# A change to a kernel

A Trainium2 kernel in raw Bass. Each change is traced through the code before it is run; then its result is given, and at the end why.

## The inputs

From the reference program:

~~~python
D_MODEL = 1024
BATCH = 1
SEQ = 256
DEPTH = 2
CHUNK = 64
N_META = 16
Q_BLOCK = 128
N_A = max(1, DEPTH // 2)
N_B = DEPTH - N_A
N_HEADS = 8
A_HEAD_DIM = D_MODEL // N_HEADS
A_KV_HEADS = 2
IDX_HEADS = 8
IDX_DIM = 64
TOPK_MAX = 256
A_Q = N_HEADS * A_HEAD_DIM
A_KV = A_KV_HEADS * A_HEAD_DIM
A_IDXQ = IDX_HEADS * IDX_DIM
A_SPLITS = [A_Q, A_Q + A_KV, A_Q + 2 * A_KV, A_Q + 2 * A_KV + A_IDXQ,
            A_Q + 2 * A_KV + A_IDXQ + IDX_DIM]
A_IN = A_Q + 2 * A_KV + A_IDXQ + IDX_DIM + IDX_HEADS
B_HEAD_DIM = D_MODEL // (2 * N_HEADS)
B_V_DIM = 2 * B_HEAD_DIM
B_Q = 2 * N_HEADS * B_HEAD_DIM
B_KV = 2 * N_HEADS * B_HEAD_DIM + N_HEADS * B_V_DIM
REL_BUCKETS = 32
REL_MAX_DIST = 128
D_FF = 2816
CONV_W = 3
EPS = 1e-6
NEG_INF = -1e30
FAR_CHUNK = 1 << 30
N_A_2 = DEPTH // 2
N_B_2 = DEPTH - N_A_2
GMLP_BLOCK = 128
GATE_DIM = 2 * D_MODEL
A_GROUPS = 8
A_GROUP_DIM = GATE_DIM // A_GROUPS
B_HEADS = 8
QK_NOPE = 128
QK_ROPE = 64
V_HEAD = 128
Q_LORA = 384
KV_LORA = 256
def setup_inputs(seed=0):
    out = dict(first_inputs(seed))
    for name, value in second_inputs(seed + 1).items():
        if name != "x":
            out[name + "_2"] = value
    return out
def setup_inputs(seed=0):
    import zlib
    import numpy as np
    out = dict(_drawn_inputs(seed))
    spreads = {}
    factors = {'qn_a': 3.452,
     'kn_a': 3.548,
     'lam_q1': 8.0,
     'conv_b': 4.437,
     'a_ln_v_g_2': 6.651,
     'a_ln_v_b_2': 8.0,
     'b_q_norm_g_2': 8.0,
     'kv_src_norm_g_2': 5.405,
     'kv_a_norm_g_2': 4.799}
    for name, (base, spread) in spreads.items():
        noise = np.random.default_rng([zlib.crc32(name.encode()), seed]).standard_normal(out[name].shape)
        drawn = base * np.exp(spread * noise) if base else spread * noise
        out[name] = __import__('jax').numpy.asarray(drawn.astype(out[name].dtype))
    for name, factor in factors.items():
        out[name] = (out[name] * factor).astype(out[name].dtype)
    return out
~~~

## The kernel

This version passes the check below. Parts that the changes do not touch are left out, as marked.

~~~python
import numpy as np
import concourse.bass as bass
from concourse import mybir
from contextlib import ExitStack
F32 = mybir.dt.float32
F32R = mybir.dt.float32r
I32 = mybir.dt.int32
ALU = mybir.AluOpType
ACT = mybir.ActivationFunctionType
AX = mybir.AxisListType
P = 128
D = 1024
DT = D // P
META = 16
T = META + 256
TOK = {"A": (META, META + P), "B": (META + P, T), "M": (0, META)}
TT = {"A": 0, "B": 1, "M": 2}
H = 8
# ... lines 19 to 21 left out
UPT = 2 * FT
# ... lines 23 to 28 left out
EPS = 1e-6
NEG = -1e30
TAKEN = -3e38
R = 4
# ... lines 33 to 41 stand in the diff
                  ("conv_b", 2 * UPT), ("norm_mix_g", 16), ("norm_mlp_g", 16), ("kv_src_g", 8),
# ... lines 43 to 53 left out
STAGES = [Stage("in", 18), Stage("wo_a", 8, loop=True), Stage("up0", UPT, loop=True, peel=True),
# ... lines 55 to 60 left out
          Stage("wo_c", 8, loop=True), Stage("mlp1", F2T, loop=True, peel=True),
# ... lines 62 to 68 stand in the diff
    _t += _s.tiles
NBLOCKS = _n
# ... lines 71 to 86 left out
def build(nc, x, meta, table, w_in_a, w_o_a, w_kv_b, w_q_b, w_o_b, w_up, w_down, a_w_in, a_w_s,
          a_b_s, a_w_out, b_w_q_a, b_w_q_b, b_w_o, kv_w_a, kv_w_b, mlp_w1, mlp_w2, positions,
          vecs, lams, consts, onehot, out):
    with ExitStack() as ctx:
        def sb(name, shape, dt=F32):
            return ctx.enter_context(nc.sbuf_tensor(name, shape, dt))
        def sem(name):
            return ctx.enter_context(nc.semaphore(name))
# ... lines 95 to 97 left out
        xh, xl = split_x[:, 0, :, :], split_x[:, 1, :, :]
        wide_h, wide_l = split_w[:, 0, :], split_w[:, 1, :]
        w_raw = sb("w_raw", [P, R, 1024])
# ... lines 101 to 107 stand in the diff
        ones = sb("ones", [P, P])
        neg_half = sb("neg_half", [P, 48])
        acc, sq_t = sb("acc", [P, T]), sb("sq_t", [P, T])
        rb = sb("rb", [P, T])
        small = sb("small", [P, 390])
# ... lines 113 to 124 stand in the diff
        aoh, aol = wide(wide_h, 2176, 8, T), wide(wide_l, 2176, 8, T)
# ... lines 126 to 133 left out
        NORMS = 9
        ms_all, rn_all, em_all = cols(3 * NORMS), cols(3 * NORMS), cols(3 * NORMS)
        def rcol(inst, tt, what=None):
            return (rn_all if what is None else what)[:, 3 * inst + tt:3 * inst + tt + 1]
# ... lines 138 to 144 left out
        S = {k: sem(k) for k in (
            "x_loaded consts_loaded params_loaded table_loaded lam_loaded rel_stored skew_loaded "
            "params2_loaded pos_loaded hi_ready lo_ready block_done tile_read x_turned "
            "x_hi x_lo squares stat_sums mean_sq rnorm rb_sums rb_ready "
            "dve_step pool_step setup_dve rel_sums lam_prod lam_sums lam_exp lam_ready "
            "out_turned out_copied out_stored").split()}
        raw_loaded = [sem(f"raw_loaded{i}") for i in range(R)]
        steps = {"dve": 0, "pool": 0}
        def done(eng, ins, which):
            steps[which] += 1
            ins.then_inc(S[which + "_step"], 1)
            eng.wait_ge(S[which + "_step"], steps[which])
# ... lines 157 to 223 left out
        def vcol(name, i, per, off):
            return vec[:, col(i, per, VC[name] + off)]
        def ring(off, n, width=T):
            return scr[:, off:off + n * width].rearrange("p (n t) -> p n t", n=n)
        u_ring, c_ring = ring(0, 4), ring(1088, 4)
        qi, ki, wi = ring(0, 4), None, None
        qi = vbuf[:, 0:1088].rearrange("p (n t) -> p n t", n=4)
# ... lines 231 to 237 stand in the diff
        on_b = vbuf[:, 0:2048].rearrange("p (t h c) -> p t h c", t=2, h=8)
        vv = vbuf[:, 0:4096].rearrange("p (t c) -> p t c", t=2)
        qk_flat = qk[:, :, :].rearrange("p n t -> p (n t)")
# ... lines 241 to 251 left out
        c_sq = scr[:, 1280:2560].rearrange("p (n t) -> p n t", n=5)
        lg = scr[:, 0:1632].rearrange("p (r m t) -> p r m t", r=LR, m=2)
# ... lines 254 to 260 stand in the diff
        fkv = cols(2)
# ... lines 262 to 271 left out
        (wi_turned, idx_relu, rel_read, idx_sc, a_sq, a_ssq, v_turned, fk_ready, v_read, fk_spread,
         kn_ready, b_sq, b_ssq, vb_read, vb_turned, fkb_ready, kb_ready, fkb_spread, ob_scaled,
         ob_hi, ob_lo, ob_turned, ob_fac, ws_turned, ws_ready, ws_summed, v_normed, sv_read, sv_done,
         gp_gelu, gp_prod, gp_hi, gp_lo, c_ssq, c_sqd, c_hi, c_lo, kp_copied, swapped, fkv_ready,
# ... lines 276 to 281 stand in the diff
        def fac(buf, r, tt):
# ... lines 283 to 285 left out
        att_sems = [sem("att_" + k) for k in (
# ... lines 287 to 303 left out
        def half_heads(att, buf, r0, tt=None):
# ... lines 305 to 313 left out
        def att_done(eng, att):
            if att.name == "b":
                eng.wait_ge(ob_lo, 5)
            else:
# ... lines 318 to 329 stand in the diff
        META_TP = {"a": stream[3], "b": stream[1]}
        bias_a = {"A": vbuf[:, 0:8 * 144].rearrange("p (h x) -> p h x", h=8),
                  "B": vbuf[:, 2944:2944 + 8 * T].rearrange("p (h x) -> p h x", h=8)}
        def sweep(eng, s, group, peel=None, straight=False):
# ... lines 334 to 371 left out
        def _(pe):
# ... lines 373 to 384 left out
                pe.wait_ge(S["tile_read"], at(i, 4 * s.tpg, s.t0 + g * s.tpg + k - R + 1))
# ... lines 386 to 404 left out
            def from_x(s, t0=0):
                base = SPLITS[s.name]
                def ready(k):
                    pe.wait_ge(S["x_lo"], base + k + 1)
# ... lines 409 to 411 left out
            def from_xb(s, t0=0):
                def ready(k):
                    pe.wait_ge(S["x_lo"], SPLITS[s.name] + k + 1)
                return dict(mh=lambda k: xbh[:, k, t0:T], ml=lambda k: xbl[:, k, t0:T], t0=t0,
                            ready=ready, nk=DT)
            def from_heads(att, t0=0):
# ... lines 418 to 420 left out
                both = (lambda k: ao[:, :, k, t0:T]) if att.name == "c" else None
# ... lines 422 to 428 stand in the diff
                    ins = pe.matmul(misc[3][:, TT[tt]:TT[tt] + 1], acc[:, lo:lo + P], ones[:, 0:1],
                                    start=True, stop=True)
                ins.then_inc(S["stat_sums"], 1)
# ... lines 432 to 439 left out
            def rb_sums(inst, t0):
                pe.wait_ge(S["rnorm"], inst + 1)
# ... lines 442 to 454 left out
            def logits(att, q_of, u):
# ... lines 456 to 465 left out
                else:
                    pairs = q_of(hh, 0)
# ... lines 468 to 475 stand in the diff
                if v >= 2:
# ... lines 477 to 482 left out
            def outputs(att, v_of, v, dst):
                hh, qt = att.units[v]
# ... lines 485 to 491 stand in the diff
                    ins = pe.matmul(dst, a, c, start=x_ == 0, stop=x_ == len(bls) - 1)
                ins.then_inc(att.pv, 1)
            def attention(att, q_of, v_of, after_first=None):
                n = len(att.units)
                own_meta = att.name != "c"
                logits(att, q_of, 0)
# ... lines 498 to 512 stand in the diff
                        if v >= 4 and v % 2 == 0:
# ... lines 514 to 588 left out
            for bk in TP_BANK:
                for x_ in range(1, 3):
                    pe.transpose(bk[:, P * x_:P * (x_ + 1)], ident, ident)
# ... lines 592 to 610 stand in the diff
                          start=True, stop=True).then_inc(S["lam_sums"], 1)
            s = ST["in"]
            qk_a = lambda hh, m: [(qk[:, hh, :], qk[:, 8 + hh // 4, :])]
# ... lines 614 to 625 stand in the diff
                    for q, tt in enumerate("AB"):
# ... lines 627 to 649 stand in the diff
                        for tt in "ABM":
                            lo, hi = TOK[tt]
# ... lines 652 to 660 stand in the diff
                if g >= 11:
                    k = g - 11
                    pe.wait_ge(a_sq, 2 + k + 1)
# ... lines 664 to 667 left out
            def last_squares_a():
                pe.wait_ge(a_sq, 10)
                head_squares(7, 9 % 4, False, a_ssq, misc[3])
                pe.wait_ge(S["tile_read"], ST["in"].t0 + 18)
# ... lines 672 to 699 left out
                pe.wait_ge(S["tile_read"], ST["kvb"].t0 + 8 + g + 1)
# ... lines 701 to 751 left out
                pe.wait_ge(S["tile_read"], ST["qb"].t0 + 8)
# ... lines 753 to 813 left out
            pe.wait_ge(S["tile_read"], s.t0)
# ... lines 815 to 896 left out
                    pe.wait_ge(S["tile_read"], s.t0 + j + 1)
# ... lines 898 to 905 left out
            pe.wait_ge(S["tile_read"], s.t0 + 12)
# ... lines 907 to 914 left out
                pe.wait_ge(S["tile_read"], ST["mlpd1"].t0 + 8)
# ... lines 916 to 925 left out
        def _(act):
# ... lines 927 to 941 left out
            def read(s, i, g, k=0):
                act.wait_ge(S["tile_read"], at(i, 4 * s.tpg, s.t0 + g * s.tpg + k + 1))
# ... lines 944 to 951 left out
                    act.wait_ge(S["tile_read"], s.t0)
# ... lines 953 to 964 left out
            def turned(att, v):
# ... lines 966 to 969 left out
                act.activation(pt[:, v % 2, 0:nb, :], TP_BANK[v % 2][:, 0:P * nb],
                               ACT.Copy).then_inc(att.pt, 1)
# ... lines 972 to 977 left out
            def meta_turned(att):
                act.wait_ge(att.mt, att.meta + 1)
                act.activation(pt_m[0:META, :, :],
                               META_TP[att.name][0:META, 0:P].rearrange("p (h t) -> p h t", h=8),
                               ACT.Copy).then_inc(att.mpt, 1)
            def attention(att):
                n = len(att.units)
                own_meta = att.name != "c"
                for u in range(-2, n + 1):
                    if 0 <= u < n:
# ... lines 988 to 998 stand in the diff
                                       ACT.Copy).then_inc(att.mo0, 1)
                    if u >= 2 and u % 2 == 0:
# ... lines 1001 to 1004 left out
                        act.activation(aoh[:, hh:hh + 2, lo:hi],
                                       PV_BANK[w % 2][:, 0:2 * P]
                                       .rearrange("p (h t) -> p h t", h=2),
                                       ACT.Copy).then_inc(att.oh, 1)
            def attention_b(att):
                n = len(att.units)
                for u in range(n + 3):
                    if u >= 3:
# ... lines 1013 to 1018 left out
                        act.activation(acc[:, 0:P], PV_BANK[v % 2][:, 0:P], ACT.Square,
                                       scale=ri[:, 2 * v:2 * v + 1],
                                       accum_out=osq[:, k:k + 1]).then_inc(att.oh, 1)
# ... lines 1022 to 1034 left out
            act.dma_start(onehot_sb[0:32, :], onehot).then_inc(S["table_loaded"], 16)
            act.dma_start(table_sb[0:32, :], table).then_inc(S["table_loaded"], 16)
            act.dma_start(lam_sb[0:64, :], lams).then_inc(S["lam_loaded"], 16)
            act.wait_ge(S["setup_dve"], 1)
# ... lines 1039 to 1074 stand in the diff
            def up(layer):
                c0 = CONV_OUT[layer]
                def conv(s, i, g):
# ... lines 1078 to 1083 left out
                    act.activation(c_ring[:, g, c0:T], u_ring[:, g, c0:T], ACT.Identity,
                                   scale=vcol("conv_w", i, 4, o + 2 * UPT + g),
# ... lines 1086 to 1129 left out
                                   scale=rcol(4, q)).then_inc(S["tile_read"], 1)
# ... lines 1131 to 1172 left out
            act.wait_ge(S["tile_read"], ST["vb"].t0)
# ... lines 1174 to 1179 left out
                                   scale=fkv[:, q:q + 1]).then_inc(S["tile_read"], 1)
# ... lines 1181 to 1187 left out
                       .then_inc(S["tile_read"], 1)
# ... lines 1189 to 1209 left out
        def _(pool):
# ... lines 1211 to 1213 left out
            def norm(inst, t0):
                n = 2 if t0 else 3
                rsqrt(rn_all[:, 3 * inst:3 * inst + n], ms_all[:, 3 * inst:3 * inst + n], n,
                      S["mean_sq"], inst + 1, S["rnorm"])
            def token_squares(name, t0):
                base = 0 if name == "x" else ST[name].t0
                for m in range(DT):
                    pool.wait_ge(S["tile_read"], base + m + 1)
                    if m == 0:
                        done(pool, pool.tensor_tensor(acc[:, t0:T], h[:, m, t0:T], h[:, m, t0:T],
                                                      ALU.mult), "pool")
                    else:
                        done(pool, pool.tensor_tensor(sq_t[:, t0:T], h[:, m, t0:T], h[:, m, t0:T],
                                                      ALU.mult), "pool")
                        ins = pool.tensor_tensor(acc[:, t0:T], acc[:, t0:T], sq_t[:, t0:T], ALU.add)
                        if m < DT - 1:
                            done(pool, ins, "pool")
                        else:
                            ins.then_inc(S["squares"], 1)
# ... lines 1233 to 1246 left out
                    pool.tensor_copy(high, gated).then_inc(ffn["hi"], 1)
# ... lines 1248 to 1254 left out
                    pool.wait_ge(S["tile_read"], at(i, 4, s.t0 + g + 1))
# ... lines 1256 to 1283 left out
            def masked_bias(qt, half):
                q, hi = TT[qt], TOK[qt][1]
                o = P if qt == "A" else 0
# ... lines 1287 to 1299 stand in the diff
                pool.wait_ge(S["tile_read"], ST["qb"].t0 + min(2 * (hh // 2) + 2, 8))
                if u >= 2:
                    pool.wait_ge(att_b.qk, att_b.base + u - 1)
# ... lines 1303 to 1307 left out
            def output_factors(k):
                f = facs(of, 0, 8, TT["AMB"[k]])
                rsqrt(f, f, 8, ob_sum, k + 1, ob_fac)
# ... lines 1311 to 1330 stand in the diff
            pool.wait_ge(roots_ready, 1)
# ... lines 1332 to 1380 left out
        def _(dve):
# ... lines 1382 to 1401 left out
            def made(s, i, g):
                dve.wait_ge(S["block_done"], at(i, 4 * s.bpg, s.n0 + (g + 1) * s.bpg))
            def out_of(s, g, k=0):
                return stream[(s.t0 + g * s.tpg + k) % R]
# ... lines 1406 to 1412 stand in the diff
                   .then_inc(S["mean_sq"], 1)
# ... lines 1414 to 1416 left out
            def norm_row(inst, t0):
                dve.wait_ge(S["rb_sums"], inst + 1)
                dve.tensor_copy(rb[:, t0:T], misc[3][:, t0:T]).then_inc(S["rb_ready"], 1)
                own("rb_ready", inst + 1)
            def norm(name, t0):
                mean_squares(NORM[name], t0)
                norm_row(NORM[name], t0)
# ... lines 1424 to 1434 left out
                       .then_inc(S["tile_read"], 1)
# ... lines 1436 to 1475 left out
            def softmax_mix(att, v):
# ... lines 1477 to 1483 left out
                dve.scalar_tensor_tensor(p0, lg[:, v % LR, 1, lo:hi], w2, p0,
                                         ALU.mult, ALU.add).then_inc(att.p, 1)
            def attention(att, score_of, beside):
                n = len(att.units)
                own_meta = att.name != "c"
                for u in range(n + 4):
                    if own_meta and u in (4, 8):
                        dve.wait_ge(fq_ready, att.fq + 1 + u // 4)
                    if u < n:
# ... lines 1493 to 1501 stand in the diff
                        w = (u - 5) // 2
# ... lines 1503 to 1547 left out
            def meta_probs(att):
# ... lines 1549 to 1562 left out
                if att.maps == 2:
                    done(dve, ins, "dve")
# ... lines 1565 to 1598 stand in the diff
                   .then_inc(S["lam_ready"], 1)
                dve.scalar_tensor_tensor(gqk[:, 0:1], vcol("qn_a", None, 0, 0), -1.0,
                                         vcol("kn_a", None, 0, 0), ALU.mult, ALU.mult)
                dve.scalar_tensor_tensor(gqk[:, 1:2], vcol("qn_b", None, 0, 0), -1.0,
                                         vcol("kn_b", None, 0, 0), ALU.mult, ALU.mult)
                done(dve, dve.tensor_scalar(gsub, vcol("subln_b", None, 0, 0), 1.0 - lam_init, None,
                                            ALU.mult), "dve")
            def topk():
                for q in range(2):
                    hi = TOK["AB"[q]][1]
                    sc = score[:, q, 0:hi]
# ... lines 1610 to 1637 left out
            def scaled_eps(inst, mul):
# ... lines 1639 to 1668 stand in the diff
                        r1 = rcol(0, q)
# ... lines 1670 to 1689 stand in the diff
                    head_factors(fk_a, 0, 2, 8, 1.0 / 128, fk_sum)
# ... lines 1691 to 1732 stand in the diff
                                      aoh[:, :, 0:META].bitcast(F32), ALU.subtract)\
                       .then_inc(att_a.mo, 1)
            def score_a(hh, qt, banks, dst, negated_top, lo, hi):
                dve.wait_ge(bias_ready, 2 * TT[qt] + 1 + hh // 4)
                return dve.tensor_tensor_reduce(out=dst[:, 0, :], in0=banks[0][:, lo:hi],
                                                in1=bias_a[qt][:, hh, :],
                                                scale=fac(fq_a, hh, TT[qt]), scalar=3e38,
# ... lines 1740 to 1751 left out
                       .then_inc(S["tile_read"], 1)
# ... lines 1753 to 1785 left out
                dve.tensor_copy(dst, out_of(s, g)[:, 0:T]).then_inc(S["tile_read"], 1)
# ... lines 1787 to 1801 left out
                   .then_inc(S["tile_read"], 1)
# ... lines 1803 to 1890 left out
                dve.wait_ge(S["tile_read"], s.t0 + 2 * (g + 1))
# ... lines 1892 to 1935 left out
                                  ALU.mult).then_inc(S["tile_read"], 1)
# ... lines 1937 to 1976 left out
                       .then_inc(S["tile_read"], 1)
# ... lines 1978 to 1991 left out
                    dve.tensor_copy(c_raw[:, g, :], bk).then_inc(S["tile_read"], 1)
# ... lines 1993 to 1995 left out
                    dve.sem_inc(S["tile_read"], 1)
# ... lines 1997 to 2010 left out
                   .then_inc(S["tile_read"], 1)
# ... lines 2012 to 2033 left out
                                      fkb[:, 0:256], ALU.mult).then_inc(S["tile_read"], 1)
# ... lines 2035 to 2104 left out
    arrays.update(vecs=vecs, lams=lams, consts=consts, onehot=onehot)
# ... lines 2106 to 2119 left out
~~~

## The check

Each version is built for the chip and then run in the instruction-level simulator with its race detector on. The run must end, and the outputs must be finite and agree with the reference within bounds. A version can fail by a data race, a semaphore race, a deadlock, NaN or inf, wrong values, a read of memory that it has not written, or a refusal by the build. The simulator fills memory that was never written with NaN and refuses most reads of bytes that still belong to an earlier tile.

## Change 1, to the kernel above

~~~diff
--- before.py
+++ after.py
@@ -33,9 +33,9 @@
 LR = 3
 LOOK = 3
 REL0 = T - 1
-RELS = 528
-SKW = T + P
-SKEW_ROW = 8 * RELS + P
+RELS = T + P
+SHIFTS = 16
+SHIFT_ROW = 8 * RELS + SHIFTS
 _at, VC = 0, {}
 for _name, _n in (("ln_attn_g", 16), ("ln_ffn_g", 16), ("kv_norm_g", 8), ("qn_a", 1), ("kn_a", 1),
                   ("qn_b", 1), ("kn_b", 1), ("subln_b", 1), ("conv_w", 2 * CONV * UPT),
@@ -62,7 +62,7 @@
           Stage("mlpd1", 8, 4, loop=True)]
 ST = {s.name: s for s in STAGES}
 WIDTH = {"gv": 512, "kvn": 512, "vb": 512}
-_n, _t = 0, 8
+_n, _t = 0, 4
 for _s in STAGES:
     _s.n0, _s.t0 = _n, _t
     _n += _s.blocks
@@ -101,7 +101,7 @@
         w_hi, w_lo = sb("w_hi", [P, R, 1024], F32R), sb("w_lo", [P, R, 1024], F32R)
         qk = sb("qk", [P, 16, T])
         vbuf = sb("vbuf", [P, 5248])
-        skew = sb("skew", [P, 8 * SKW])
+        skew = sb("skew", [P, 3200])
         scr = sb("scr", [P, 2560])
         vec = sb("vec", [P, NV])
         cst = sb("cst", [P, NCONST])
@@ -113,12 +113,13 @@
         bank = [ctx.enter_context(nc.psum_tensor(f"bank{i}", [P, 512], F32)) for i in range(8)]
         stream, misc = bank[:4], bank[4:]
         rel_rows = nc.dram_tensor("rel_rows", (8 * RELS,), F32, kind="Internal").ap()
-        rel_skewed = nc.dram_tensor("rel_skewed", (P * (SKEW_ROW + 1),), F32, kind="Internal").ap()
+        rel_shifted = nc.dram_tensor("rel_shifted", (SHIFTS * (SHIFT_ROW + 1),), F32,
+                                     kind="Internal").ap()
         ident = cst[:, C_ID:C_ID + P]
         swap = cst[:, C_SWAP:C_SWAP + P]
         headcol = cst[:, C_HS:C_HS + 2]
-        x_nat = vbuf[:, 0:3072].rearrange("p (t d) -> p t d", t=3)
-        sk = skew[:, :].rearrange("p (h x) -> p h x", h=8)
+        x_nat = skew[:, 0:3072].rearrange("p (t d) -> p t d", t=3)
+        sk = skew[:, 0:8 * T].rearrange("p (h x) -> p h x", h=8)
         def wide(buf, off, n, width):
             return buf[:, off:off + n * width].rearrange("p (n t) -> p n t", n=n)
         xbh, xbl = wide(wide_h, 0, 8, T), wide(wide_l, 0, 8, T)
@@ -231,7 +232,9 @@
         ki, wi = vbuf[:, 1088:1360], vbuf[:, 1360:1632]
         vr_a = vbuf[:, 1632:2176].rearrange("p (n t) -> p n t", n=2)
         vn_a = vbuf[:, 2176:2944].rearrange("p (t c) -> p t c", t=3)
-        score, keep = qk[:, 10:12, :], qk[:, 12:14, :]
+        score = qk[:, 10:12, :]
+        ident_r = wide_h[:, 4352:4480]
+        keep = wide_h[:, 4480:5024].rearrange("p (q t) -> p q t", q=2)
         wn, best = of[:, 0:16], of[:, 16:24]
         vr_b = vbuf[:, 0:2176].rearrange("p (n t) -> p n t", n=8)
         vn_b = vbuf[:, 2176:5248].rearrange("p (t c) -> p t c", t=3)
@@ -254,7 +257,8 @@
         pt = scr[:, 1632:2400].rearrange("p (r b c) -> p r b c", r=2, b=3)
         lg_m = sq_t[:, 0:256].rearrange("p (m h t) -> p m h t", m=2, h=8)
         pt_m = vbuf[:, 2048:2176].rearrange("p (h t) -> p h t", h=8)
-        onehot_sb, table_sb, lam_sb = skew[:, 0:RELS], skew[:, 528:536], skew[:, 540:544]
+        onehot_sb, table_sb, lam_sb = (qk_flat[:, 0:RELS], qk_flat[:, 400:408],
+                                       qk_flat[:, 412:416])
         rel_sb = scr[:, 0:RELS]
         cols_late = cols(3)
         lam_prod, lam_neg, lam_e = cols(2), cols(1), cols(2)
@@ -276,6 +280,7 @@
          fkv_spread, rotated, hg_ready, fk_sum, fq_sum, ln_var, ln_rstd, rot_ang, rot_sin, q_padded,
          idx_used, ob_sum, skew_masked) = [sem(k) for k in names]
         fq_ready, half_added = sem("fq_ready"), sem("half_added")
+        x_kept, x_squared = sem("x_kept"), sem("x_squared")
         keep_ready, bias_ready, fq_negated, roots_ready = [sem(k) for k in "keep_ready bias_ready fq_negated roots_ready".split()]
         ffn = {k: sem(f"ffn_{k}") for k in ("cin", "ca", "cd", "silu", "gated", "hi", "lo")}
         mlp = {k: sem(f"mlp_{k}") for k in ("hi", "sq", "lo")}
@@ -318,12 +323,18 @@
                 eng.wait_ge(att.ol, att.ob + 8)
             if att.name == "a":
                 eng.wait_ge(att.mo, att.meta + 1)
+        SKEW_IN = 16 * P // SHIFTS
+        INDEX = {6: [0, 1], 7: [2, 3, 4], 8: [5, 6, 7], 9: [8, 9], 10: [10, 11], 11: [12, 13],
+                 12: [14, 15]}
+        def INDEX_BANK(n):
+            return misc[n % 3] if n < 8 else misc[n % 2]
         KEY_TILES = {2: [0], 3: [1], 4: [2, 3], 5: [4, 5], 6: [6, 7]}
         ROTARY_TILES = {1: [0, 1], 2: [2, 3]}
-        FIRST_BLOCKS = {2: 0, 4: 1, 6: 2}
+        FIRST_BLOCKS = {1: 0, 3: 1, 7: 2}
         TURNED_B = [("A", 0, 4, stream[2]), ("A", 4, 4, stream[3]), ("M", 0, 8, misc[2]),
                     ("B", 0, 4, misc[0]), ("B", 4, 4, misc[1])]
         LG_BANK = [[misc[0], misc[1]], [stream[2], stream[3]]]
+        X_BANK = stream + misc
         TP_BANK = [misc[2], misc[3]]
         PV_BANK = [stream[0], stream[1]]
         META_LG = {"a": [misc[1]], "b": [stream[0], stream[1]]}
@@ -422,7 +433,7 @@
                 return dict(mh=lambda k: aoh[:, k, t0:T], ml=lambda k: aol[:, k, t0:T], t0=t0,
                             ready=ready, nk=DT, both=both)
             def stat_sums(inst, t0):
-                pe.wait_ge(S["squares"], inst + 1)
+                pe.wait_ge(S["squares"], inst)
                 tiles = "AB" if t0 else "ABM"
                 for tt in tiles:
                     lo = TOK[tt][0]
@@ -468,8 +479,16 @@
                     for x_, (qv, kv) in enumerate(pairs):
                         ins = pe.matmul(LG_BANK[u % 2][0][:, lo:hi],
                                         qv[:, TOK[qt][0]:TOK[qt][1]], kv[:, lo:hi],
-                                        start=x_ == 0, stop=x_ == len(pairs) - 1)
+                                        start=x_ == 0,
+                                        stop=x_ == len(pairs) - 1 and att.name != "a")
+                    if att.name == "a":
+                        pe.wait_ge(keep_ready, TT[qt] + 1)
+                        ins = pe.matmul(LG_BANK[u % 2][0][:, lo:hi], ident_r,
+                                        keep[:, TT[qt], lo:hi], start=False, stop=True)
                 ins.then_inc(att.qk, 1)
+            def keep_warm(dst, n):
+                for _ in range(n):
+                    pe.matmul(dst[:, 0:T], xh[:, 0, 0:P], xh[:, 1, :], start=True, stop=True)
             def turn_probs(att, v):
                 hh, qt = att.units[v]
                 pe.wait_ge(att.p, att.base + v + 1)
@@ -485,7 +504,7 @@
                 pe.wait_ge(att.pt, att.base + v + 1)
                 bls = att.blocks(qt)
                 for x_, bl in enumerate(bls):
-                    rows = TOK[bl][1] - TOK[bl][0]
+                    rows = P if att.name == "a" else TOK[bl][1] - TOK[bl][0]
                     prob = pt[0:rows, v % 2, x_, :]
                     val = v_of(hh, bl)[0:rows, :]
                     a, c = (prob, val) if att.name == "b" else (val, prob)
@@ -498,15 +517,16 @@
                 if own_meta:
                     after_first()
                     meta_logits(att, q_of)
+                    keep_warm(stream[2], 16)
                 logits(att, q_of, 1)
                 for u in range(n + 1):
                     if u + 2 < n:
                         logits(att, q_of, u + 2)
                     if u < n:
                         turn_probs(att, u)
-                    if u == 4 and own_meta:
+                    if u == 8 and own_meta:
                         meta_turn(att)
-                    if u == 7 and own_meta:
+                    if u == 11 and own_meta:
                         meta_outputs(att, v_of)
                     if u >= 1:
                         v = u - 1
@@ -592,19 +612,16 @@
             pe.wait_ge(S["setup_dve"], 1)
             pe.wait_ge(S["x_loaded"], 48)
             for c in range(DT):
-                if c >= R:
-                    pe.wait_ge(S["tile_read"], c - R + 1)
                 for tt in "ABM":
                     lo, hi = TOK[tt]
-                    ins = pe.transpose(stream[c % R][:, lo:hi],
+                    ins = pe.transpose(X_BANK[c][:, lo:hi],
                                        x_nat[0:hi - lo, TT[tt], c * P:(c + 1) * P],
                                        ident[0:hi - lo, 0:hi - lo])
                 ins.then_inc(S["x_turned"], 1)
             def tables():
                 pe.wait_ge(S["table_loaded"], 32)
-                pe.matmul(misc[0][0:8, 0:512], table_sb[0:32, :], onehot_sb[0:32, 0:512],
-                          start=True, stop=True)
-                pe.matmul(misc[1][0:8, 0:RELS - 512], table_sb[0:32, :], onehot_sb[0:32, 512:RELS],
+                pe.wait_ge(x_kept, 4)
+                pe.matmul(misc[0][0:8, 0:RELS], table_sb[0:32, :], onehot_sb[0:32, :],
                           start=True, stop=True).then_inc(S["rel_sums"], 1)
                 pe.wait_ge(S["lam_prod"], 1)
                 pe.matmul(misc[1][:, 64:66], ones[0:64, :], lam_prod[0:64, :],
@@ -614,12 +631,10 @@
             v_a = lambda hh, bl: vn_a[:, TT[bl], P * (hh // 4):P * (hh // 4 + 1)]
             for g in range(18):
                 product(s, None, g, m=8 if g == 5 else P, **from_x(s))
-                if g == 0:
-                    stat_sums(0, 0)
                 if g == 1:
+                    tables()
+                if g == 5:
                     rb_sums(0, 0)
-                if g == 2:
-                    tables()
                 if g == 6:
                     pe.wait_ge(S["tile_read"], s.t0 + 6)
                     pe.wait_ge(S["rb_ready"], 1)
@@ -627,23 +642,22 @@
                         ins = pe.transpose(misc[3][:, 8 * q:8 * q + 8],
                                            wi[0:8, TOK[tt][0]:TOK[tt][1]], ident[0:8, 0:8])
                     ins.then_inc(wi_turned, 1)
-                if g in (7, 8):
-                    q = g - 7
-                    lo, hi = TOK["AB"[q]]
-                    for hh in range(H):
-                        n = 8 * q + hh
-                        if n >= 2:
-                            pe.wait_ge(idx_relu, n - 1)
-                        else:
-                            pe.wait_ge(rel_read, 1)
-                        e = 64 * (hh % 2)
-                        pe.matmul(misc[n % 2][:, 0:hi], qi[e:e + 64, hh // 2, lo:hi],
-                                  ki[e:e + 64, 0:hi], start=True, stop=True).then_inc(idx_sc, 1)
+                for n in INDEX.get(g, []):
+                    lo, hi = TOK["AB"[n // 8]]
+                    if n == 0:
+                        pe.wait_ge(rel_read, 1)
+                    elif n >= 8:
+                        pe.wait_ge(idx_relu, n - 1)
+                    elif n >= 3:
+                        pe.wait_ge(idx_relu, n - 2)
+                    e = 64 * (n % 2)
+                    pe.matmul(INDEX_BANK(n)[:, 0:hi], qi[e:e + 64, n % 8 // 2, lo:hi],
+                              ki[e:e + 64, 0:hi], start=True, stop=True).then_inc(idx_sc, 1)
                 if g == 10:
                     for k in range(2):
                         pe.wait_ge(a_sq, k + 1)
                         head_squares(8 + k, k % 4, False, a_ssq)
-                if g == 12:
+                if g == 13:
                     pe.wait_ge(S["tile_read"], s.t0 + 10)
                     pe.wait_ge(idx_relu, 16)
                     for k in range(2):
@@ -652,9 +666,9 @@
                             ins = pe.transpose(misc[k][0:hi - lo, P * TT[tt]:P * TT[tt] + P],
                                                vr_a[:, k, lo:hi], ident)
                     ins.then_inc(v_turned, 1)
-                if g == 14:
+                if g == 15:
                     pe.wait_ge(fk_ready, 1)
-                    pe.wait_ge(v_read, 1)
+                    pe.wait_ge(v_read, 2)
                     for k in range(2):
                         ins = spread(misc[k], lambda tt: fac(fk_a, k, TT[tt]), "ABM")
                     ins.then_inc(fk_spread, 1)
@@ -988,11 +1002,11 @@
                         turned(att, u)
                     if u + 2 < n:
                         exps(att, u + 2)
-                    if u == 1 and own_meta:
+                    if u == 5 and own_meta:
                         meta_exps(att)
-                    if u == 4 and own_meta:
+                    if u == 8 and own_meta:
                         meta_turned(att)
-                    if u == 8 and own_meta:
+                    if u == 12 and own_meta:
                         act.wait_ge(att.mpv, att.meta + 1)
                         act.activation(aoh[:, :, 0:META],
                                        META_LG["a"][0][:, 0:P].rearrange("p (h t) -> p h t", h=8),
@@ -1039,36 +1053,58 @@
             act.activation(nm[:, 0:1], ones[:, 0:1], ACT.Copy)
             act.wait_ge(S["params_loaded"], 16)
             for c in range(DT):
-                act.wait_ge(S["tile_read"], c + 1)
-                act.activation(xh[:, c, :], h[:, c, :], ACT.Copy,
+                act.wait_ge(S["x_turned"], c + 1)
+                act.activation(xh[:, c, :], X_BANK[c][:, 0:T], ACT.Copy,
                                scale=vcol("ln_attn_g", None, 0, c)).then_inc(S["x_hi"], 1)
                 if c in FIRST_BLOCKS:
                     n = FIRST_BLOCKS[c]
                     act.wait_ge(raw_loaded[n % R], ARRIVED[n])
                     act.activation(w_hi[:, n % R, :], w_raw[:, n % R, :], ACT.Copy)\
                        .then_inc(S["hi_ready"], 1)
+            for c in range(4, DT):
+                act.activation(h[:, c, :], X_BANK[c][:, 0:T], ACT.Copy).then_inc(x_kept, 1)
             def in_after(s, i, g):
-                if g == 2:
+                if g == 1:
                     act.wait_ge(S["lam_sums"], 1)
                     act.activation(lam_e, misc[1][:, 64:66], ACT.Exp).then_inc(S["lam_exp"], 1)
-                if g in (6, 7) or g >= 10:
-                    k = g - 6 if g < 10 else g - 8
-                    read(s, i, g)
-                    if k == 0:
-                        act.wait_ge(S["rel_stored"], 16)
-                    if k >= 4:
-                        act.wait_ge(a_ssq, k - 3)
-                    src = qk[:, 8 + k, :] if k < 2 else qk[:, k - 2, :]
-                    act.activation(u_ring[:, k % 4, :], src, ACT.Square).then_inc(a_sq, 1)
-                if g in (7, 8):
-                    hi = TOK["AB"[g - 7]][1]
-                    for hh in range(H):
-                        n = 8 * (g - 7) + hh
-                        act.wait_ge(idx_sc, n + 1)
-                        if n >= 4:
-                            act.wait_ge(idx_used, n - 3)
-                        act.activation(c_ring[:, n % 4, 0:hi], misc[n % 2][:, 0:hi], ACT.Relu)\
-                           .then_inc(idx_relu, 1)
+                if 1 <= g <= 3:
+                    tt = "ABM"[g - 1]
+                    n = TOK[tt][1] - TOK[tt][0]
+                    act.activation(scr[0:n, 1088:2112], x_nat[0:n, TT[tt], :], ACT.Square,
+                                   accum_out=ms_all[0:n, TT[tt]:TT[tt] + 1]).then_inc(x_squared, 1)
+                if g >= 6:
+                    if g == 6:
+                        act.wait_ge(S["tile_read"], s.t0 + 6)
+                    act.wait_ge(S["block_done"], s.n0 + g + 1)
+                    bk = stream[(s.t0 + g) % R][:, 0:T]
+                    if g not in (8, 9):
+                        k = g - 6 if g < 10 else g - 8
+                        if k == 0:
+                            act.wait_ge(S["rel_stored"], 16)
+                        if k >= 4:
+                            act.wait_ge(a_ssq, k - 3)
+                        act.activation(u_ring[:, k % 4, :], bk, ACT.Square).then_inc(a_sq, 1)
+                    dst = (qk[:, 8 + g - 6, :] if g < 8 else vr_a[:, g - 8, :] if g < 10
+                           else qk[:, g - 10, :])
+                    act.activation(dst, bk, ACT.Copy).then_inc(S["tile_read"], 1)
+                for n in INDEX.get(g, []):
+                    hi = TOK["AB"[n // 8]][1]
+                    act.wait_ge(idx_sc, n + 1)
+                    if n >= 4:
+                        act.wait_ge(idx_used, n - 3)
+                    act.activation(c_ring[:, n % 4, 0:hi], INDEX_BANK(n)[:, 0:hi], ACT.Relu)\
+                       .then_inc(idx_relu, 1)
+                if g == 14:
+                    act.wait_ge(v_turned, 1)
+                    ins = value_a(act, 0)
+                    ins.then_inc(v_read, 1)
+            def value_a(eng, k):
+                for tt in "ABM":
+                    n = TOK[tt][1] - TOK[tt][0]
+                    ins = eng.activation(vn_a[0:n, TT[tt], P * k:P * (k + 1)],
+                                         misc[k][0:n, P * TT[tt]:P * TT[tt] + P], ACT.Copy,
+                                         scale=rcol(0, TT[tt])[0:n, :])
+                return ins
             stage("in", in_after)
             attention(att_a)
             stage("wo_a", residual)
@@ -1287,13 +1323,10 @@
                 dst = bias_a[qt][:, 4 * half:4 * half + 4, :]
                 g = inv_fq[:, 12 * half + q:12 * half + q + 10:3].unsqueeze(2)
                 pool.wait_ge(roots_ready, half + 1)
-                pool.wait_ge(S["skew_loaded"], 16)
+                pool.wait_ge(S["skew_loaded"], SKEW_IN)
                 pool.wait_ge(skew_masked, 1)
-                done(pool, pool.tensor_tensor(dst, sk[:, 4 * half:4 * half + 4, o:o + hi],
-                                              g.to_broadcast([P, 4, hi]), ALU.mult), "pool")
-                pool.wait_ge(keep_ready, q + 1)
-                pool.tensor_tensor(dst, dst, keep[:, q, 0:hi].unsqueeze(1).to_broadcast([P, 4, hi]),
-                                   ALU.add).then_inc(bias_ready, 1)
+                pool.tensor_tensor(dst, sk[:, 4 * half:4 * half + 4, o:o + hi],
+                                   g.to_broadcast([P, 4, hi]), ALU.mult).then_inc(bias_ready, 1)
             def pad_queries(u):
                 hh, qt = att_b.units[u]
                 e = 64 * (hh % 2)
@@ -1311,20 +1344,20 @@
                 pool.wait_ge(ob_fac, k + 1)
             pool.memset(q_pad[:, :, :, :], 0.0)
             done(pool, pool.memset(mx[:, 0:12], 0.5), "pool")
-            token_squares("x", 0)
-            norm(0, 0)
             pool.wait_ge(rel_read, 1)
             pool.dma_start(rel_rows.rearrange("(h x) -> h x", h=8), rel_sb[0:8, :])\
                 .then_inc(S["rel_stored"], 16)
             pool.wait_ge(S["rel_stored"], 16)
-            pool.dma_start(bass.AP(rel_skewed.tensor, 0, [[SKEW_ROW + 1, P], [1, 8 * RELS]]),
-                           bass.AP(rel_rows.tensor, 0, [[0, P], [1, 8 * RELS]]))\
+            pool.dma_start(bass.AP(rel_shifted.tensor, 0, [[SHIFT_ROW + 1, SHIFTS], [1, 8 * RELS]]),
+                           bass.AP(rel_rows.tensor, 0, [[0, SHIFTS], [1, 8 * RELS]]))\
                 .then_inc(S["rel_stored"], 16)
+            norm(0, 0)
             pool.wait_ge(S["rel_stored"], 32)
-            pool.wait_ge(S["lam_ready"], 1)
-            pool.dma_start(sk, bass.AP(rel_skewed.tensor, P - 1,
-                                       [[SKEW_ROW, P], [RELS, 8], [1, SKW]]))\
-                .then_inc(S["skew_loaded"], 16)
+            for p0 in range(0, P, SHIFTS):
+                pool.dma_start(sk[p0:p0 + SHIFTS, :, :],
+                               bass.AP(rel_shifted.tensor, P - 1 - p0,
+                                       [[SHIFT_ROW, SHIFTS], [RELS, 8], [1, T]]))\
+                    .then_inc(S["skew_loaded"], 16)
             rsqrt(fk_a[:, 0:6], fk_a[:, 0:6], 6, fk_sum, 1, fk_ready)
             pool.wait_ge(fq_sum, att_a.fq)
             query_roots(0)
@@ -1406,7 +1439,7 @@
             def own(name, n):
                 dve.wait_ge(S[name], n)
             def mean_squares(inst, t0):
-                dve.wait_ge(S["stat_sums"], inst + 1)
+                dve.wait_ge(S["stat_sums"], inst)
                 n = 2 if t0 else 3
                 ms = ms_all[:, 3 * inst:3 * inst + n]
                 dve.tensor_scalar(ms, misc[3][:, 0:n], 1.0 / D, EPS, ALU.mult, ALU.add)\
@@ -1493,9 +1526,9 @@
                         softmax_scores(att, u, score_of)
                     if 1 <= u <= n:
                         softmax_norm(att, u - 1)
-                    if u == 3 and own_meta:
+                    if u == 7 and own_meta:
                         meta_scores(att)
-                    if u == 4 and own_meta:
+                    if u == 8 and own_meta:
                         meta_probs(att)
                     beside(u)
                     if u >= 5 and u % 2 == 1:
@@ -1565,34 +1598,32 @@
                     ins = dve.tensor_tensor(lms[0], lms[0], lms[1], ALU.add)
                 ins.then_inc(att.mp, 1)
             dve.memset(ones[:, :], 1.0)
+            dve.memset(vn_a[:, 2, :], 0.0)
+            dve.memset(ms_all[:, 0:3], 1.0)
             dve.memset(osq, 0.0)
             dve.memset(neg_half[:, :], -0.5).then_inc(S["setup_dve"], 1)
             own("setup_dve", 1)
             dve.wait_ge(S["params_loaded"], 16)
-            for c in range(DT + 1):
-                if c < DT:
-                    dve.wait_ge(S["x_turned"], c + 1)
-                    dve.tensor_copy(h[:, c, :], stream[c % R][:, 0:T]).then_inc(S["tile_read"], 1)
-                if c >= 1:
-                    k = c - 1
-                    dve.wait_ge(S["x_hi"], k + 1)
-                    dve.scalar_tensor_tensor(xl[:, k, :], h[:, k, :],
-                                             vcol("ln_attn_g", None, 0, k),
-                                             xh[:, k, :].bitcast(F32), ALU.mult, ALU.subtract)\
-                       .then_inc(S["x_lo"], 1)
-                if c - 1 in FIRST_BLOCKS:
-                    n = FIRST_BLOCKS[c - 1]
+            for c in range(DT):
+                dve.wait_ge(S["x_hi"], c + 1)
+                dve.scalar_tensor_tensor(xl[:, c, :], X_BANK[c][:, 0:T],
+                                         vcol("ln_attn_g", None, 0, c),
+                                         xh[:, c, :].bitcast(F32), ALU.mult, ALU.subtract)\
+                   .then_inc(S["x_lo"], 1)
+                if c in FIRST_BLOCKS:
+                    n = FIRST_BLOCKS[c]
                     dve.wait_ge(S["hi_ready"], n + 1)
                     dve.tensor_tensor(w_lo[:, n % R, :], w_raw[:, n % R, :],
                                       w_hi[:, n % R, :].bitcast(F32), ALU.subtract)\
                        .then_inc(S["lo_ready"], 1)
+                if c < 4:
+                    dve.tensor_copy(h[:, c, :], X_BANK[c][:, 0:T]).then_inc(S["tile_read"], 1)
             lam_init = 0.8 - 0.6 * float(np.exp(-0.3))
             def tables():
                 dve.wait_ge(S["rel_sums"], 1)
-                dve.tensor_scalar(rel_sb[0:8, 0:512], misc[0][0:8, 0:512], -1.0, None, ALU.mult)
+                dve.tensor_scalar(rel_sb[0:8, :], misc[0][0:8, 0:RELS], -1.0, None, ALU.mult)\
+                   .then_inc(rel_read, 1)
                 dve.wait_ge(S["lam_exp"], 1)
-                dve.tensor_scalar(rel_sb[0:8, 512:RELS], misc[1][0:8, 0:RELS - 512], -1.0, None,
-                                  ALU.mult).then_inc(rel_read, 1)
                 done(dve, dve.tensor_tensor(lam_neg, lam_e[:, 1:2], lam_e[:, 0:1], ALU.subtract),
                      "dve")
                 dve.tensor_scalar(lam_neg, lam_neg, -lam_init, None, ALU.add)\
@@ -1639,30 +1670,36 @@
                 n = 2 if inst >= NORM["gv"] else 3
                 done(dve, dve.tensor_scalar(e_scaled[:, 0:n], em_all[:, 3 * inst:3 * inst + n],
                                             float(mul), None, ALU.mult), "dve")
+            def first_mean_squares():
+                dve.wait_ge(x_squared, 3)
+                ms = ms_all[:, 0:3]
+                dve.tensor_scalar(ms, ms, 1.0 / D, EPS, ALU.mult, ALU.add)\
+                   .then_inc(S["mean_sq"], 1)
+                own("mean_sq", 1)
+                done(dve, dve.tensor_scalar(em_all[:, 0:3], ms, EPS, None, ALU.mult), "dve")
             def in_after(s, i, g):
+                if g == 4:
+                    first_mean_squares()
+                if g == 6:
+                    norm_row(0, 0)
                 if g == 0:
-                    norm("in", 0)
-                if g == 1:
                     dve.wait_ge(S["lam_loaded"], 16)
                     dve.tensor_tensor(lam_prod[0:64, :], lam_sb[0:64, 0:2], lam_sb[0:64, 2:4],
                                       ALU.mult).then_inc(S["lam_prod"], 1)
-                made(s, i, g)
-                bk = out_of(s, g)
-                if g == 0:
-                    dst, src = ki, bk[:, 0:T]
-                elif g < 5:
-                    dst, src = qi[:, g - 1, :], bk[:, 0:T]
-                elif g == 5:
-                    dst, src = wi[0:8, :], bk[0:8, 0:T]
-                elif g < 8:
-                    dst, src = qk[:, 8 + g - 6, :], bk[:, 0:T]
-                elif g < 10:
-                    dst, src = vr_a[:, g - 8, :], bk[:, 0:T]
-                else:
-                    dst, src = qk[:, g - 10, :], bk[:, 0:T]
-                dve.tensor_copy(dst, src).then_inc(S["tile_read"], 1)
-                if g == 2:
+                if g < 6:
+                    made(s, i, g)
+                    bk = out_of(s, g)
+                    if g == 0:
+                        dst, src = ki, bk[:, 0:T]
+                    elif g < 5:
+                        dst, src = qi[:, g - 1, :], bk[:, 0:T]
+                    else:
+                        dst, src = wi[0:8, :], bk[0:8, 0:T]
+                    dve.tensor_copy(dst, src).then_inc(S["tile_read"], 1)
+                if g == 1:
                     tables()
+                if g == 3:
+                    dve.tensor_copy(ident_r, ident)
                 if g == 6:
                     dve.wait_ge(wi_turned, 1)
                     for q in range(2):
@@ -1670,20 +1707,18 @@
                         ins = dve.tensor_scalar(wn[:, 8 * q:8 * q + 8], misc[3][:, 8 * q:8 * q + 8],
                                                 r1, r1, ALU.mult, ALU.mult)
                     done(dve, ins, "dve")
-                if g in (7, 8):
-                    q = g - 7
+                for n in INDEX.get(g, []):
+                    q = n // 8
                     hi = TOK["AB"[q]][1]
                     sc = score[:, q, 0:hi]
-                    for hh in range(H):
-                        n = 8 * q + hh
-                        dve.wait_ge(idx_relu, n + 1)
-                        if hh == 0:
-                            dve.tensor_scalar(sc, c_ring[:, n % 4, 0:hi], wn[:, n:n + 1], None,
-                                              ALU.mult).then_inc(idx_used, 1)
-                        else:
-                            dve.scalar_tensor_tensor(sc, c_ring[:, n % 4, 0:hi], wn[:, n:n + 1],
-                                                     sc, ALU.mult, ALU.add).then_inc(idx_used, 1)
-                        dve.wait_ge(idx_used, n + 1)
+                    dve.wait_ge(idx_relu, n + 1)
+                    if n % 8 == 0:
+                        dve.tensor_scalar(sc, c_ring[:, n % 4, 0:hi], wn[:, n:n + 1], None,
+                                          ALU.mult).then_inc(idx_used, 1)
+                    else:
+                        dve.wait_ge(idx_used, n)
+                        dve.scalar_tensor_tensor(sc, c_ring[:, n % 4, 0:hi], wn[:, n:n + 1],
+                                                 sc, ALU.mult, ALU.add).then_inc(idx_used, 1)
                 if g == 10:
                     scaled_eps(0, 1.0)
                     dve.wait_ge(a_ssq, 2)
@@ -1691,42 +1726,42 @@
                 if g == 12:
                     dve.wait_ge(fk_sum, 1)
                     scaled_eps(0, 128.0)
-                if g == 13:
+                if g == 14:
                     dve.wait_ge(v_turned, 1)
-                    for k in range(2):
-                        for tt in "ABM":
-                            n = TOK[tt][1] - TOK[tt][0]
-                            ins = dve.tensor_scalar(vn_a[0:n, TT[tt], P * k:P * (k + 1)],
-                                                    misc[k][0:n, P * TT[tt]:P * TT[tt] + P],
-                                                    rcol(0, TT[tt])[0:n, :], None, ALU.mult)
+                    for tt in "ABM":
+                        n = TOK[tt][1] - TOK[tt][0]
+                        ins = dve.tensor_scalar(vn_a[0:n, TT[tt], P:2 * P],
+                                                misc[1][0:n, P * TT[tt]:P * TT[tt] + P],
+                                                rcol(0, TT[tt])[0:n, :], None, ALU.mult)
                     ins.then_inc(v_read, 1)
-                if g == 15:
+                if g == 16:
                     dve.wait_ge(fk_spread, 1)
                     for k in range(2):
                         ins = dve.scalar_tensor_tensor(qk[:, 8 + k, :], qk[:, 8 + k, :],
                                                        gqk[:, 0:1], misc[k][:, 0:T],
                                                        ALU.mult, ALU.mult)
                     ins.then_inc(kn_ready, 1)
-                if g == 16:
-                    dve.wait_ge(S["skew_loaded"], 16)
+                if g == 15:
+                    dve.wait_ge(S["skew_loaded"], SKEW_IN)
                     dve.memset(sk[0:64, :, 208:T], -NEG).then_inc(skew_masked, 1)
                     dve.wait_ge(skew_masked, 1)
                 if g == 15:
                     dve.wait_ge(a_ssq, 6)
                     query_sums(att_a, 0)
             def in_late(s, i, g):
-                if 9 <= g < 16:
-                    for _ in range(2):
-                        next(selection, None)
+                for _ in range({9: 1, 11: 1, 12: 1, 13: 2, 14: 2, 16: 2, 17: 3}.get(g, 0)):
+                    next(selection, None)
             stage("in", in_after, in_late)
             dve.wait_ge(fq_ready, att_a.fq)
             def rest_of_selection(u):
                 if u == 0:
                     dve.wait_ge(a_ssq, 10)
                     query_sums(att_a, 1)
-                if 2 <= u < 8:
+                if u < 7:
                     next(selection, None)
-                if u == 12:
+                if u == 0:
+                    next(selection, None)
+                if u == 16:
                     dve.wait_ge(att_a.mo0, att_a.meta + 1)
                     dve.tensor_tensor(aol[:, :, 0:META],
                                       META_LG["a"][0][:, 0:P].rearrange("p (h t) -> p h t", h=8),
~~~

### Trace

1. Hunks in order.
- `RELS` 528→400, `SHIFTS`=16, `SHIFT_ROW`=3216; first `t0` 8→4.
- `skew` stays 3200 wide (was 8·400); `rel_shifted` has 16·3217 = 51472 elements.
- `x_nat` moves from `vbuf` to `skew[:, 0:3072]`; `sk` = `skew[:, 0:2176]`.
- `keep`, `ident_r` move into `wide_h` (4352:5024); `onehot_sb`, `table_sb`, `lam_sb` move to `qk_flat[0:416]`.
- New semaphores `x_kept`, `x_squared`; `SKEW_IN`=128; `INDEX`, `INDEX_BANK`, `X_BANK`.
- PE: `squares` count lowered; mask matmul in `logits`; `keep_warm`; `rows = P`; meta steps later; x transposes into 8 banks; `tables`; index matmuls.
- ACT: reads `X_BANK`, squares `x_nat`, evacuates g ≥ 6, `value_a`.
- Pool: mask add and `token_squares("x")` removed; skew load in 8 DMAs.
- DVE: memsets, `first_mean_squares`, `ident_r` copy, shifted steps.

2. `tile_read` count. DVE increments for c < 4 (4 = new `t0`), then g = 0..5 (to t0+6); ACT takes over at g = 6. Can the increments of the two engines mix? ACT has `if g == 6: act.wait_ge(S["tile_read"], s.t0 + 6)` before its first one, so counts 11..22 are ACT's alone. PE's `t0+10` wait at g = 13 means the g = 8, 9 copies into `vr_a`, as wanted.

3. X banks. PE writes `X_BANK[c]`; ACT waits `x_turned ≥ c+1`; DVE waits `x_hi ≥ c+1`, so for banks 0–3 ACT has finished before DVE reads. For banks 4–7 ACT reads again: `for c in range(4, DT): act.activation(h[:, c, :], X_BANK[c][:, 0:T], ACT.Copy)`, while DVE's `xl[:, c, :]` reads the same bank. The Trainium skill, "PSUM — Partial Sum Buffer", counts ScalarE-read against VectorE-read in one bank as a collision. What orders them? After c = 7 ACT meets `FIRST_BLOCKS[7]`: it waits on `raw_loaded[2]` and writes `w_hi`; no wait on `x_lo` is printed. DVE's read of bank 7 starts on `x_hi ≥ 8`; ACT's second read of bank 7 comes four instructions later. DVE's read of bank 4 starts on `x_hi ≥ 5`, and ACT never observes its end. No semaphore closes these read pairs: a possible bank conflict, depending on timing.

4. PE overwriting misc banks. `tables()` writes `misc[0]` (bank 4) and `misc[1]` (bank 5) at g = 1. `pe.wait_ge(x_kept, 4)` covers ACT; `from_x.ready(k)` waits `x_lo ≥ base+k+1` through k = 7 in product g = 0, which covers DVE. `rb_sums` into `misc[3]` at g = 5 follows both. Stream banks are guarded by the `tile_read … - R + 1` wait: g = 0 needs 4+0−4+1 = 1, the DVE copy of bank 0. Closed.

5. `x_nat` against the skew load. `x_nat` is `skew[0:1024]` (A), `[1024:2048]` (B), `[2048:3072]` (M). ACT reads these at g = 1, 2, 3 (`x_squared` 1, 2, 3). The 8 DMAs write `skew[0:2176]`, overlapping all three. Before them Pool runs `norm(0, 0)`, whose `rsqrt` is handed `S["mean_sq"], 1` as its wait; `first_mean_squares` increments that only after `dve.wait_ge(x_squared, 3)`. The body of `rsqrt` is left out; on its arguments the chain holds. The PE transposes of `x_nat` precede everything. The removed `lam_ready` wait guarded tables that no longer live in `skew`.

6. DRAM indices. Row i of `rel_shifted` is written at 3217i .. 3217i+3199; last end 51454 < 51472. Reads: offset 127−p0 + 3216i + 400h + x. Relative to row i's start: 127−(p0+i)+400h+x. Minimum at p = 127: 0. Maximum at p = 0, h = 7, x = 271: 127+2800+271 = 3198 ≤ 3199. Every byte read was written. Eight DMAs × 16 = 128 = `SKEW_IN`, and both waiters wait for the full count. `sk` width 272: A uses o = 128, hi = 144 → 272; B uses 0:272. In bounds.

7. `rel_stored`. Pool waits 16, issues the second DMA, waits 32. ACT waits 16 at g = 6 before writing `u_ring[0]` = `scr[0:272]` over `rel_sb`; 16 can only come from the first DMA because Pool's own wait separates them.

8. Tables in `qk_flat[0:416]` (`qk[:,0]`, part of `qk[:,1]`). ACT overwrites them at g = 10, 11 after `block_done`, which follows PE's `tables()` in matmul order. DVE's read of `lam_sb` precedes `lam_prod` → `lam_sums` → ACT's wait at g = 1. Closed by that wait.

9. ACT squares. `scr[0:n, 1088:2112]` is written at g = 1, 2, 3: partitions 0:128 twice, then 0:16. The lines are `act.activation(scr[0:n, 1088:2112], x_nat[...], ACT.Square, accum_out=...).then_inc(x_squared, 1)` with no wait on `x_squared` between trips. Between them ACT runs the stage's weight work, whose waits are left out. These are three same-engine writes to one range, later followed by `c_ring` Relu writes (`scr[1088:2176]`) at g = 6. Is the later one ordered? ACT's wait on `tile_read ≥ t0+6` observes DVE's g = 5 copy, which follows DVE's `x_squared ≥ 3` wait at g = 4: yes. For the first three the Trainium skill says ScalarE's queue is strict FIFO but gives no completion rule for write after write. `ms_all[:, 0:3]` memset precedes the `setup_dve` increment on DVE, and ACT waits on it; rows 16:128 of the M column hold 1.0.

10. Index banks. n: 0→m0, 1→m1, 2→m2, 3→m0 (`idx_relu ≥ 1`), 5→m2 (≥ 3), 7→m1 (≥ 5, n = 4 read), 8→m0 (≥ 7, n = 6), 9→m1 (≥ 8, n = 7), 15→m1 (≥ 14). n = 0 waits `rel_read` (DVE's read of m0). n = 1 writes `misc[1]`, last read by ACT's `lam_e` Exp; `rel_read` now fires before DVE's `lam_exp` wait. PE's `tile_read ≥ t0+6` at g = 6 follows DVE's `tables()` at g = 1, which waits `lam_exp`: covered. n = 2 writes bank 6 after `x_kept` and `x_lo`. `head_squares` at g = 10 may target a misc bank; its default is left out.

11. DVE score. The trailing `wait_ge(idx_used, n+1)` is gone; n = 15 writes `score[:,1]` at g = 12, and `in_late` calls `next(selection)` after `scaled_eps(0, 128.0)`. Selection steps: 1+1+1+2+2+2+3 = 12 in the stage, 8 after, 20 in all (14+6 before). The first three steps (g = 9, 11, 12) concern q = 0, whose last write n = 7 (g = 8) is observed only at n = 9's `idx_used ≥ 9`, issued in g = 9 ahead of `in_late`. For q = 1 the start lies later, behind the `done` wait in `scaled_eps(0, 128.0)` at g = 12; the generator's body is left out.

12. `v_read` takes one increment each from ACT (`misc[0]`) and DVE (`misc[1]`), different banks; PE waits for 2. `rows = P` reads `vn_a[:, 2]` rows 16:128, zeroed by the memset; `x_nat` has left `vbuf`, so the zeros stand. `pt` rows are copied whole from `TP_BANK`, pre-filled by the identity transposes. `keep_warm` writes `stream[2]` = `LG_BANK[1][0]`; it follows `after_first`, which for "a" waits `tile_read ≥ t0+18`, but it also runs for any other `own_meta` user of `attention`. `ident_r` and `keep` are F32R; PE's `keep_ready` wait follows DVE's `ident_r` copy in DVE order.

13. Weighing. No count mismatch, deadlock or out-of-bounds access appears. Open items are all ordering: ACT and DVE reading banks 4–7 with no semaphore between them (step 3, earliest, timing-dependent, reads only), and repeated ACT writes to `scr` (step 9). None is certain on every schedule, and the real write hazards (`x_nat` under the skew DMAs, `misc[0..1]` under `tables`) are closed by `norm(0, 0)` and `pe.wait_ge(x_kept, 4)`. The forecast is a pass, with a data race from step 3 as the main alternative.

Verdict before the run: it passes the check (chance of passing: 57 in 100).

### Result

The version failed with a data race.

~~~text
PsumBankConflict: PSUM bank conflict (core 0): DVE READ(bank4) and the earlier Activation READ(bank4) both use PSUM bank 4, partitions 0-31, and nothing orders them: the earlier instruction is Activation instruction #18 and engine DVE is only synchronized with Activation instructions through #13.
Prior Instruction I-9806 : ACT Activation out=[dt.float32@h_set+1088:[[2176, 128], [1, 272]]] in=[dt.float32@bank4_set:[[512, 128], [1, 272]], 0, 1, 0] func=ActivationFunctionType.Copy  update:S[x_kept]++1
Current Instruction I-13168 : DVE TensorScalarPtr wait:S[x_hi]>=5 out=[dt.float32r@split_x_set+3264:[[4352, 128], [1, 272]]] in=[dt.float32@bank4_set:[[512, 128], [1, 272]], dt.float32@vec_set+4:[[482, 128], [1, 1]], dt.float32@split_x_set+1088:[[4352, 128], [1, 272]]] op0=AluOpType.mult reverse0=False op1=AluOpType.subtract reverse1=False apply_transpose=False is_tensor_scalar_addr=False is_scalar_tensor_tensor=True is_tensor_tensor_scan=False negate_second_output=False  update:S[x_lo]++1
~~~

## Why change 1 failed

Another version passed the same check. Against the failing version:

~~~diff
--- before.py
+++ after.py
@@ -1062,6 +1062,7 @@
                     act.activation(w_hi[:, n % R, :], w_raw[:, n % R, :], ACT.Copy)\
                        .then_inc(S["hi_ready"], 1)
             for c in range(4, DT):
+                act.wait_ge(S["x_lo"], c + 1)
                 act.activation(h[:, c, :], X_BANK[c][:, 0:T], ACT.Copy).then_inc(x_kept, 1)
             def in_after(s, i, g):
                 if g == 1:
@@ -1070,11 +1071,14 @@
                 if 1 <= g <= 3:
                     tt = "ABM"[g - 1]
                     n = TOK[tt][1] - TOK[tt][0]
+                    if g > 1:
+                        act.wait_ge(x_squared, g - 1)
                     act.activation(scr[0:n, 1088:2112], x_nat[0:n, TT[tt], :], ACT.Square,
                                    accum_out=ms_all[0:n, TT[tt]:TT[tt] + 1]).then_inc(x_squared, 1)
                 if g >= 6:
                     if g == 6:
                         act.wait_ge(S["tile_read"], s.t0 + 6)
+                        act.wait_ge(x_squared, 3)
                     act.wait_ge(S["block_done"], s.n0 + g + 1)
                     bk = stream[(s.t0 + g) % R][:, 0:T]
                     if g not in (8, 9):
~~~

The rule is in the Trainium skill, "PSUM — Partial Sum Buffer": two engines on one bank × quadrant at once collide, read against read included. The message agrees and fails any such pair that nothing orders.

Bank 4 is `X_BANK[4]`. DVE's `scalar_tensor_tensor(xl[:, c, :], X_BANK[c][:, 0:T], ...)` for c = 4 (I-13168) waits only for `x_hi >= 5`, which is Activation #13. ACT then issues `xh` for c = 5, 6, 7 and the `w_hi` copy. After those it rereads the bank in `act.activation(h[:, c, :], X_BANK[c][:, 0:T], ACT.Copy)` (I-9806, offset 1088 = 4·272), which is #18. ACT has no wait on `x_lo` between these reads, and DVE never waits on `x_kept`. Banks 5–7 have the same gap. Before the change ACT read `h` from SBUF, so only DVE read these transposes.

The repair `act.wait_ge(S["x_lo"], c + 1)` holds the reread until DVE's read has completed, which cures the fault. On a chip an overlap would raise `PSUM_COLLISION` and return wrong data; whether the timing overlaps there is not run.

The passing version also closes the repeated `scr[0:n, 1088:2112]` writes with `x_squared` waits.

The trace in hindsight. Step 3 found the reported pair ("No semaphore closes these read pairs") but graded it "a possible bank conflict, depending on timing". Step 13 then discounted it as "timing-dependent, reads only" and "None is certain on every schedule".

Two assumptions went unchecked: that reads are milder, and that the check needs a real overlap in time. The skill page cited in step 3 counts read against read, and the check runs a race detector, whose message faults the pair because "nothing orders them". The printed loop `for c in range(4, DT):` has no wait, so the missing order holds on every schedule. It was also the earliest open item.

Step 3 miscounts: ACT's second read of bank 7 comes five instructions after its first (`w_hi`, then `h` for c = 4, 5, 6, 7), not four. Step 9's `scr` concern was left open; whether it fails alone is not run.

To carry over. When a change makes ScalarE and VectorE both read one PSUM bank, check every read by each engine, including a later second read, for a semaphore against the other engine's read. A pair on one bank × quadrant with none fails the check whatever the timing.
